# A change to a kernel

A Trainium2 kernel in raw Bass. Each change is traced through the code before it is run; then its result is given, and at the end why.

## The inputs

From the reference program:

~~~python
D_MODEL = 1024
BATCH = 1
SEQ = 256
DEPTH = 1
HEAD_DIM = 64
RWKV_HEADS = 6
RWKV_W = RWKV_HEADS * HEAD_DIM
D_DECAY_LORA = 64
D_AAA_LORA = 64
D_GATE_LORA = 128
RWKV_SPLITS = (RWKV_W, RWKV_W, RWKV_W, D_DECAY_LORA, D_AAA_LORA, D_GATE_LORA)
RWKV_COLS = sum(RWKV_SPLITS)
GN_EPS = 64e-5
NSA_Q_HEADS = 6
NSA_KV_GROUPS = 2
NSA_Q_PER_KV = NSA_Q_HEADS // NSA_KV_GROUPS
NSA_W = NSA_Q_HEADS * HEAD_DIM
NSA_KV_W = NSA_KV_GROUPS * HEAD_DIM
NSA_N_BRANCH = 3
NSA_SPLITS = (NSA_W,) + (NSA_KV_W,) * 6 + (NSA_Q_HEADS * NSA_N_BRANCH,)
NSA_COLS = sum(NSA_SPLITS)
CMP_LEN = 32
CMP_STRIDE = 16
CMP_HIDDEN = 128
SEL_LEN = 64
SEL_TOPK = 16
WINDOW = 512
Q_BLOCK = 64
FORCED_BONUS = 1e3
NEG_INF = -1e30
S5_GROUPS = 16
S5_CH = 16
S5_W = S5_GROUPS * S5_CH
S5_STATE = 64
DT_MIN = 0.001
DT_MAX = 0.1
D_MIX = RWKV_W + NSA_W + S5_W
N_IN = RWKV_COLS + NSA_COLS + S5_W
D_FF = 2816
CONV_W = 3
PLE_DIM = 256
NORM_EPS = 1e-6
DEPTH_2 = 2
N_POOL_LAYERS = DEPTH_2 // 2
ATTN_BLOCK = 128
def setup_inputs(seed=0):
    out = dict(first_inputs(seed))
    for name, value in second_inputs(seed + 1).items():
        if name != "x":
            out[name + "_2"] = value
    return out
def setup_inputs(seed=0):
    import zlib
    import numpy as np
    out = dict(_drawn_inputs(seed))
    spreads = {}
    factors = {'post_mix_norm': 3.738,
     'pre_ffn_norm': 3.498,
     'post_ffn_norm': 4.765,
     'rw_k_k': 7.73,
     'rw_k_a': 4.228,
     'rw_gn_w': 4.828,
     'rw_gn_b': 4.522,
     'cmp_pe_k': 64.0,
     'cmp_pe_v': 8.0,
     's5_lam_re': 64.0,
     's5_lam_im': 25.6,
     's5_log_dt': 26.544,
     's5_b_re': 36.896,
     's5_b_im': 35.752,
     's5_c_re': 36.808,
     's5_c_im': 36.28,
     'conv_b': 3.578,
     'ple_norm': 8.0,
     'ada_b_2': 3.27,
     'norm1_g_2': 7.089,
     'norm2_g_2': 4.892,
     'pool_scale_2': 3.654,
     'kv_norm_g_2': 8.0,
     'kv_ada_b_2': 8.0,
     'ffn_conv_b_2': 8.0}
    for name, (base, spread) in spreads.items():
        noise = np.random.default_rng([zlib.crc32(name.encode()), seed]).standard_normal(out[name].shape)
        drawn = base * np.exp(spread * noise) if base else spread * noise
        out[name] = __import__('jax').numpy.asarray(drawn.astype(out[name].dtype))
    for name, factor in factors.items():
        out[name] = (out[name] * factor).astype(out[name].dtype)
    return out
~~~

## The kernel

This version passes the check below. Parts that the changes do not touch are left out, as marked.

~~~python
import math
from contextlib import ExitStack
import concourse.bass as bass
from concourse import mybir
F32 = mybir.dt.float32
F32R = mybir.dt.float32r
ALU = mybir.AluOpType
ACT = mybir.ActivationFunctionType
AX = mybir.AxisListType
P = 128
T = 256
D = 1024
KT = D // P
FF = 2816
FT = FF // P
HD = 64
BANKS = 8
# ... lines 18 to 20 left out
FAR = 1.0e32
# ... lines 22 to 40 left out
    return sorted(s, reverse=True)
class Ledger:
    def __init__(self, eng, own):
        self.eng, self.own, self.count, self.open = eng, own, {}, {}
    def emit(self, ins, signal=None, value=None):
        signal = signal or self.own
        ins.then_inc(signal, 1)
        self.count[signal.name] = value or self.count.get(signal.name, 0) + 1
        self.open[signal.name] = (signal, self.count[signal.name])
    def settle(self):
        for signal, value in self.open.values():
            self.eng.wait_ge(signal, value)
        self.open = {}
def two_block_kernel(nc, a, out):
    ctx = ExitStack()
    with ctx:
        sems = {}
        def sem(name):
            if name not in sems:
                sems[name] = ctx.enter_context(nc.semaphore(name))
            return sems[name]
        def sb(name, cols, rows=P):
            return ctx.enter_context(nc.sbuf_tensor(name, [rows, cols], F32))
        def shaped(flat, *dims):
            names = "abcdef"[:len(dims)]
            return flat.rearrange(f"p ({' '.join(names)}) -> p {' '.join(names)}", **dict(zip(names, dims)))
        ident = sb("ident", P)
        ones_mean = sb("ones_mean", P)
        head_ones = sb("head_ones", P)
        head_mean = sb("head_mean", P)
        head_center = sb("head_center", P)
        masks = shaped(sb("masks", 6 * P), 6, P)
# ... lines 73 to 89 stand in the diff
        drv = sb("drv", 32)
        cond = sb("cond", KT)
        mod = sb("mod", 112)
        gsc = sb("gsc", 40)
        pT = shaped(sb("pT", 2 * T), 2, T)
        h = shaped(sb("h", KT * T), KT, T)
        rs = sb("rs", 16)
        gn_small = shaped(sb("gn_small", 24), 2, 3, 2, 2)
        HN, ARENA0, ARENA = SLOTS * SLOT, SLOTS * SLOT + 2 * KT * T, 27520
        def place(name, off, dtype, *dims):
            with ExitStack() as brief:
                if off:
                    brief.enter_context(nc.sbuf_tensor(name + "_offset", [P, off], F32))
                flat = brief.enter_context(nc.sbuf_tensor(name, [P, math.prod(dims)], dtype))
# ... lines 104 to 106 left out
        hn = place("hn", HN, F32, KT, T)
        hn_lo = place("hn_lo", HN, F32R, KT, T)
        hn_hi = place("hn_hi", HN + KT * T, F32R, KT, T)
        arena = place("arena", ARENA0, F32, 1, ARENA)[:, 0, :]
        def at(off, *dims):
            n = math.prod(dims)
            assert off + n <= ARENA, (off, dims)
            flat = arena[:, off:off + n]
            return flat if len(dims) == 1 else shaped(flat, *dims)
        def parts(name, off, *dims):
            assert off + math.prod(dims) <= ARENA
            return place(name, ARENA0 + off, F32R, *dims)
        banks = ctx.enter_context(nc.psum_tensor("banks", [P, BANKS, 512], F32))
# ... lines 120 to 171 left out
        HI0 = ARENA - HI_SLOTS * SLOT
        ring_hi = parts("ring_hi", HI0, HI_SLOTS, SLOT)
# ... lines 174 to 186 stand in the diff
        dotok = at(12288, 2, D)
        dst = at(14336, 4, 4)
        hn2 = at(14400, KT, T)
        hn2_lo, hn2_hi = parts("hn2_lo", 14400, KT, T), parts("hn2_hi", 16448, KT, T)
        assert 18496 <= HI0
        outt = at(0, 2, D)
# ... lines 193 to 226 left out
        for name, src in vecs:
# ... lines 228 to 231 left out
        def col(name, i=0):
            return par[:, row0[name] + i:row0[name] + i + 1]
        def cols(name, n, i=0):
            return par[:, row0[name] + i:row0[name] + i + n]
# ... lines 236 to 284 left out
        chunk_landed, chunk_used = {}, {}
        used_at = {}
# ... lines 287 to 293 left out
        def chunk_view(key):
            flat = chunk_flat(key)[0]
            if len(chunk_src[key]) > 1:
                n = chunk_src[key][0].shape[2]
                whole = shaped(flat, KT, 256 // n, n)
                return [whole[:, :, i, :] for i in range(256 // n)]
            return [shaped(flat, *chunk_src[key][0].shape[1:])]
# ... lines 301 to 308 stand in the diff
        free_rank = {}
        def given_back(job):
            if job[0] in ("wd", "xs"):
                i = job[1]
                if i in (1, 3):
                    return (sem("h_ready"), KT) if i == 1 else (sem("x_split"), KT * 4)
                if i == 4:
                    return sem("eb_scaled"), KT
                if i == 9:
                    return sem("hn_ready"), KT
                if i == 7:
                    return sem("x_split"), KT * (9 if job[0] == "wd" else 8)
                return sem("x_split"), KT * {0: 1, 2: 3, 5: 5, 6: 7, 8: 11}[i]
            if job[0] == "ug" and job[1] == 0:
                return sem("act_split"), job[2] + 1
            if job[0] == "uu" and job[1] > 0:
                return sem("act_split"), FT * job[1] + job[2] + 1
            if job[0] == "pg":
                return sem("h_ready"), 2 * KT + job[1] + 1
            if job[0] == "pp":
                return sem("x_split"), KT * 5 + job[1] + 1
            if job[0] == "dt":
                return sem("x_split"), KT * 9 + 2 * job[1] + 2
            if job[0] == "gw":
# ... lines 333 to 339 stand in the diff
            while k < n:
                m = min(n - k, P - (r + k) % P)
                pieces.append((r + k, m, src[k:k + m, :]))
# ... lines 343 to 358 left out
            return KEEP[3] if i == 9 else TM[i]
        @block.tensor
# ... lines 361 to 377 stand in the diff
                    chunk_no[key] = len(chunk_no)
                    landed_count[slot] += 16 * len(chunk_src[key])
                    chunk_landed[key] = (landed[slot], landed_count[slot])
                    if key in early:
                        pe.wait_ge(sem("early_lo"), early.index(key) + 1)
                    elif key in split:
                        split_no[key] = len(split_no)
                        pe.wait_ge(sem("lo_ready"), split_no[key] + 1)
                    else:
                        pe.wait_ge(*chunk_landed[key])
                used_at[key] = job_no[current[0]]
                chunk_used[key] = (psum_ready, used_at[key] + 1)
                if key in split or key in early:
                    k, n = KT if key in early else chunk_src[key][0].shape[1], 0
                    n = chunk_flat(key)[0].shape[1] // k
                    return [shaped(part, k, n) for part in chunk_flat(key)[1:]]
                return chunk_view(key)
            def copied(job):
                pe.wait_ge(*freed(job))
            def mm(o, l, r, start=True, stop=True, **k):
                return nc.tensor.matmul(o, l, r, start=start, stop=stop, **k)
            def close(ins, jobs=1):
                ins.then_inc(psum_ready, jobs)
# ... lines 401 to 421 left out
            def split_tile(job, key, c0, x):
                b = opened(job)
                w = chunk(key)
                for k in range(KT):
                    last = three_passes(b[:, 0:T], [v[:, k, c0:c0 + P] for v in w], [v[:, k, :] for v in x],
                                        k == 0, k == KT - 1)
                close(last)
# ... lines 429 to 436 left out
            def first_tiles(rnd, jobs, x, ks=tuple(range(KT))):
                low, high = x
                todo = []
                for job, key, c0 in jobs:
                    b = opened(job)[:, 0:T]
                    todo.append((b, [v[:, :, c0:c0 + P] for v in chunk(key)]))
                for n, k in enumerate(ks):
                    pe.wait_ge(sem("x_high"), KT * (rnd + 1) + n + 1)
                    for b, (w_lo, w_hi) in todo:
                        mm(b, w_hi[:, k, :], high[:, k, :], start=(n == 0), stop=False)
                        mm(b, w_lo[:, k, :], high[:, k, :], start=False, stop=False)
                for t, (b, (_, w_hi)) in enumerate(todo):
                    for n, k in enumerate(ks):
                        if t == 0:
                            pe.wait_ge(sem("x_split"), KT * (rnd + 1) + n + 1)
                        last = mm(b, w_hi[:, k, :], low[:, k, :], start=False, stop=(n == KT - 1))
                    close(last)
# ... lines 454 to 470 left out
            def projection(rnd, name, key, x, ms=None, ks=tuple(range(KT))):
                tiles = [((name, m), (key, m // 2), 128 * (m % 2)) for m in range(8)]
                first_tiles(rnd, tiles[:4], x, ks)
                for t in tiles[4:7]:
                    split_tile(*t, x)
                if ms is None:
                    split_tile(*tiles[7], x)
                    return
                b = opened(tiles[7][0])
                current_job = current[0]
                b_ms = opened(("ms", ms[0]))
                current[0] = current_job
                mean_square_of(ms[0], b_ms, ms[1], (0, 1, 2, 3, 4, 5))
                w = chunk(tiles[7][1])
                for k in range(KT):
                    last = three_passes(b[:, 0:T], [v[:, k, 128:256] for v in w], [v[:, k, :] for v in x],
                                        k == 0, k == KT - 1)
                close(last)
                mean_square_of(ms[0], b_ms, ms[1], (6, 7))
                if ms[0] != 1:
                    spread(ms[0])
            def mean_square(i, sq):
# ... lines 493 to 523 stand in the diff
                turn(("xT", j), [xtok[:, s, (2 * j + k) * P:(2 * j + k + 1) * P] for k in range(2) for s in range(2)])
            pe.wait_ge(sem("mean_ready"), 1)
            mean_square(0, hn)
# ... lines 527 to 569 left out
            def compressed_hidden():
# ... lines 571 to 574 left out
                for lp in range(16):
                    for x in (0, 1):
                        for i in range(4):
                            v, g = i // 2, i % 2
                            pos = col("pe_v" if v else "pe_k", lp).broadcast_to([P, NCMP])
                            last = mm(b[32 * i:32 * i + NCMP, 0:P], pos if x else kcs[:, 2 * v + g, 2 * lp:2 * lp + 225:16],
                                      w1[v][:, lp, :], start=(lp == x == 0), stop=(lp == 15 and x == 1),
                                      tile_position=(0, 32 * i))
# ... lines 583 to 709 left out
            for s in range(2):
# ... lines 711 to 794 left out
                for c in range(3):
                    for p in range(2):
                        last = mm(b[64 * p:64 * p + 64, c * P:c * P + P], tok4[:, 3, c, p * HD:p * HD + HD],
                                  KEEP[2][:, p, c, :], start=False, stop=False, skip_group_check=True)
                copied(("st", 3 if s == 0 else 6))
                copied(("rt", s))
                for q in range(max(1, 4 * s), 4 * s + 4):
                    for c in range(3):
                        o = c * P + 32 * (q % 4)
                        last = mm(b[:, o:o + 32], ST[:, q - 1, c, :], W[9][:, c, 32 * q:32 * q + 32],
# ... lines 805 to 811 stand in the diff
                b = opened(("gm", c))
                close(mm(b[:, 0:T], head_center[:, :], zs[:, c, :]))
# ... lines 814 to 838 left out
            def ffn(f, first, ms):
                tiles = [((nm, f, 2 * i + x), (nm, f, i), 128 * x) for i in range(FT // 2) for nm in ("ug", "uu")
# ... lines 841 to 844 left out
                for m in range(4):
                    if f == 0 and m == 2:
                        b = opened(("ms", 4))
                        pe.wait_ge(sem("eb_sum"), 1)
                        for s in range(2):
                            last = mm(b[:, s:s + 1], hn[:, 0, s * P:s * P + P], ones_mean[:, 0:1], start=(s == 0),
                                      skip_group_check=True)
# ... lines 852 to 859 left out
                    for c in range(3):
# ... lines 861 to 874 left out
                        if c < 2:
                            last.then_inc(sem("down_used"), 1)
                            down_used[0] += 1
                            chunk_used[key] = (sem("down_used"), down_used[0])
# ... lines 879 to 884 stand in the diff
            ple(6)
            ple(7)
            spread(2)
            ffn(0, 1, (3, sqb))
# ... lines 889 to 904 stand in the diff
                    yield first_tiles(6, [(("dk", c, br, i), ("kv", 4 * br + c), 128 * i) for br in range(2)
                                          for i in range(2)], (hn_lo, hn_hi))
                for br in range(2 if c == 0 else 0, 3):
                    for i in range(2):
                        yield split_tile(("dk", c, br, i), ("kv", 4 * br + c), 128 * i, (hn_lo, hn_hi))
# ... lines 910 to 938 left out
            def dil_turn(i):
# ... lines 940 to 942 left out
                src = dsc[:, i % 2, 0:n * P]
# ... lines 944 to 988 left out
            def take(job):
                eng.wait_ge(psum_ready, job_no[job] + 1)
                return bank_of(job)
# ... lines 992 to 1016 left out
        def _(sp):
# ... lines 1018 to 1023 left out
            for n, key in enumerate(order):
                if n >= SLOTS:
                    sp.wait_ge(*chunk_used[order[n - SLOTS]])
                if n == SLOTS:
                    small_inputs(sp)
                for dst, src in zip(chunk_view(key), chunk_src[key]):
                    sp.dma_start(dst, src).then_inc(landed[n % SLOTS], 16)
# ... lines 1031 to 1037 left out
        def _(pool):
            led = Ledger(pool, sem("pool_own"))
            g = nc.gpsimd
            def keep_if(o, op, base, cm, pattern, fill=0.0, signal=None):
                led.settle()
                led.emit(g.affine_select(out=o, in_=o, compare_op=op, fill=fill, base=base, pattern=pattern,
                                         channel_multiplier=cm), signal)
# ... lines 1045 to 1050 left out
            led.emit(g.memset(ident[:, :], 0.0), sem("ident_ready"))
            keep_if(ident[:, :], ALU.not_equal, 0, 1, [[-1, P]], 1.0, sem("ident_ready"))
            led.emit(g.memset(ones_mean[:, :], 1.0 / D), sem("mean_ready"))
# ... lines 1054 to 1074 left out
            led.emit(g.tensor_tensor(L16M, L16M, L8M, ALU.subtract))
            keep_if(row_ok[:, :], ALU.is_ge, -31, 1, [[P, 2]])
            led.emit(g.memset(shaped(scan_keep[:, :], 8, 32)[:, :, 0], 0.0))
            led.emit(g.iota(dist[:, :, :], pattern=[[P, 2], [-1, T]], base=0, channel_multiplier=1,
                            allow_small_or_imprecise_dtypes=True))
            led.emit(g.iota(cdist[:, :, :], pattern=[[P, 2], [-16, NCMP]], base=-31, channel_multiplier=1,
# ... lines 1081 to 1089 stand in the diff
            led.settle()
            led.emit(g.memset(hid[:, :, :], 0.0))
            led.emit(g.memset(csc[:, :, :, :], 0.0), sem("consts"))
# ... lines 1093 to 1120 left out
            def turned_in(j):
# ... lines 1122 to 1124 left out
                led.emit(g.tensor_tensor(w[:, 2, 1, :], w[:, 0, 1, :], w[:, 1, 0, :], ALU.subtract), sem("s5_in"))
            turned_in(0)
            for j in range(8):
                if j < 7:
                    turned_in(j + 1)
                w = s5w[:, j % 2]
                pool.wait_ge(sem("s5_out"), j + 1)
                if j >= 2:
# ... lines 1133 to 1138 stand in the diff
                    pool.wait_ge(sem("hi_ready"), split_no[key] + 1)
                    led.emit(g.tensor_tensor(low, raw, high.bitcast(F32), ALU.subtract), sem("lo_ready"))
            order = sorted(split_no, key=split_no.get)
# ... lines 1142 to 1167 stand in the diff
            def placed(job):
                modulation_before(job)
                dve.wait_ge(*freed(job))
            def tt(o, x, y, op, signal=None, value=None):
                led.emit(v.tensor_tensor(o, x, y, op), signal, value)
            def ts(o, x, s1, op0, s2=None, op1=ALU.bypass, signal=None, value=None):
                led.emit(v.tensor_scalar(o, x, s1, s2, op0, op1) if s2 is not None else
                         v.tensor_scalar(o, x, s1, None, op0), signal, value)
            def stt(o, x, s, y, op0, op1, signal=None, value=None):
                led.emit(v.scalar_tensor_tensor(out=o, in0=x, scalar=s, in1=y, op0=op0, op1=op1), signal, value)
            def copy(o, x, signal=None, value=None):
                led.emit(v.tensor_copy(o, x), signal, value)
            def rec(o, x, signal=None):
                led.emit(v.reciprocal(o, x), signal)
            settle = led.settle
            MUL, ADD, SUB = ALU.mult, ALU.add, ALU.subtract
            def low_part(n, low, x, high):
# ... lines 1185 to 1190 stand in the diff
                dve.wait_ge(sem("dve_own"), n)
            def norm_scale(i):
                placed(("ms", i))
                rec(rs_of(i)[:, 2:4], rs_of(i)[:, 0:2], sem("rs_small"))
                return take(("wd", i))[:, 0:T], norm_slots(i)
            def scaled_parts(i, gain, rnd, high, low, signal, shift=None, slots=None):
                wide, x = slots or norm_scale(i)
                n = len(x)
                for step in range(KT + n - 1):
# ... lines 1200 to 1204 left out
                    if step >= n - 1:
# ... lines 1206 to 1208 left out
                        if shift is None:
                            tt(low[:, k, :], y, high[:, k, :].bitcast(F32), SUB, sem("x_split"))
# ... lines 1211 to 1217 left out
            def early_low(c):
                raw, low, high = chunk_flat(early[c])
                dve.wait_ge(sem("early_hi"), c + 1)
                tt(low, raw, high.bitcast(F32), SUB, sem("early_lo"))
            early_low(0)
            placed(("ms", 0))
            rec(rs[:, 2:4], rs[:, 0:2], sem("rs_small"))
# ... lines 1225 to 1227 left out
            scaled_parts(0, lambda k: col("pre_mix", k), -1, hn_hi, hn_lo, sem("x_scaled"),
# ... lines 1229 to 1234 left out
            ts(drv[:, 17:20], cols("k_a", 3), -1.0, MUL, 1.0, ADD, signal=sem("derived"))
            dve.wait_ge(sem("later_in"), later_total)
            copy(shaped(dt_wide[0:8, :], 2, HD), dt_rows[0:8, :].unsqueeze(2).broadcast_to([8, 2, HD]), sem("dt_spread"))
            b = take(("par", 1))
            copy(par[:, 384:6 * P + 8], b[:, 0:392], *freed(("par", 1)))
            b = take(("pT",))
            copy(pT[:, :, :], shaped(b, 2, T), *freed(("pT",)))
# ... lines 1242 to 1248 stand in the diff
            dve.wait_ge(sem("s5_dt"), 1)
            tt(z(1), lre, z(0), MUL)
            tt(z(3), lim, z(0), MUL, sem("s5_lr"))
            settle()
            ts(z(4), z(3), 1.0 / (2 * math.pi), MUL, MAGIC, ADD)
# ... lines 1254 to 1266 left out
            ts(z(6), z(6), 3.1415925, ALU.min, -3.1415925, ALU.max, signal=sem("s5_angle"))
# ... lines 1268 to 1299 left out
            for ri, (x, y, op) in enumerate(((0, 1, SUB), (1, 0, ADD))):
# ... lines 1301 to 1305 left out
                for bb in range(2):
                    ts(bdup[:, ri, :, bb, :], bmul[:, ri], block2[:, bb:bb + 1], MUL,
                       signal=sem("b_ready") if ri and bb else None)
# ... lines 1309 to 1316 left out
            for ri in range(2):
                for bb in range(2):
                    last = ri == 1 and bb == 1
                    o = CT[:, ri].rearrange("p f (a b c) -> p f a b c", a=4, b=2)[:, :, :, bb, :]
                    ts(o, pb[:, ri, :, :, bb, :], block2[:, bb:bb + 1], MUL, -1.0 if ri else 1.0, MUL,
                       signal=freed(("cT",))[0] if last else None, value=freed(("cT",))[1] if last else None)
# ... lines 1323 to 1375 left out
            for j in range(8):
# ... lines 1377 to 1381 left out
                if j == 2:
                    b = take(("vc",))
                    for x in range(3):
                        ts(vbd[0:96, :, x, :], shaped(b[0:96, 0:P], 2, HD), block3[0:96, x:x + 1], MUL,
                           signal=freed(("vc",))[0] if x == 2 else None, value=freed(("vc",))[1] if x == 2 else None)
# ... lines 1387 to 1575 left out
            def add_normed_split(i, gain, y, rnd, high, low):
                wide, x = norm_scale(i)
                scaled = []
                for k in range(KT + 2):
# ... lines 1580 to 1587 left out
                    if k >= 2:
                        dve.wait_ge(sem("h_copied"), k - 1)
                        tt(low[:, k - 2, :], x[(k - 2) % 3], high[:, k - 2, :].bitcast(F32), SUB, sem("x_split"))
            def ffn(f):
# ... lines 1592 to 1605 left out
                def act_low(j):
                    dve.wait_ge(sem("act_ready"), FT * f + j + 1)
                    tt(act_lo[:, j, :], in_psum(j), act_hi[:, j, :].bitcast(F32), SUB, sem("act_split"))
# ... lines 1609 to 1640 left out
            scaled_parts(2, lambda k: col("pre_ffn", k), 1, hn_hi, hn_lo, sem("x_scaled"))
            for n, (l, sc, gn) in enumerate(((0, 1, cols("norm1", 8)), (0, 4, cols("norm2", 8)), (2, 1, cols("kv_norm", 8)),
                                             (1, 1, cols("norm1", 8, 8)), (1, 4, cols("norm2", 8, 8)))):
                c0 = 48 * l + 8 * sc
                stt(gsc[:, 8 * n:8 * n + 8], mod[:, c0:c0 + 8], 1.0, gn, ADD, MUL, sem("gains"))
            ffn(0)
            dve.wait_ge(sem("eb_squares"), 4)
            for n in (4, 2, 1):
# ... lines 1649 to 1655 stand in the diff
                                         ALU.bitwise_and))
            settle()
            for br in (1, 2):
                m = bdist[:, br, :, :]
                ts(m, m.bitcast(mybir.dt.int32), 1.0, ALU.min, FAR, MUL)
# ... lines 1661 to 1664 left out
            for k in range(KT):
                stt(eb[:, k, :], eb[:, k, :], col("ple_norm", k), wide, MUL, MUL, sem("eb_scaled"))
# ... lines 1667 to 1670 left out
            for m in range(KT + 1):
                if m < KT:
                    dve.wait_ge(sem("pg_act"), m + 1)
                    g = bank_of(("pg", m))[:, 0:T]
                    stt(g, g, 1.0, eb[:, m, :], ADD, MUL)
                    gated.append((g, led.count["dve_own"]))
                if m:
                    g, n = gated[m - 1]
# ... lines 1679 to 1702 stand in the diff
            settle()
            modulated(6, 1, 5, hn_lo, hn_hi, 24)
            ffn(1)
            settle()
            wide, _ = modulated(7, 2, 6, hn_lo, hn_hi, 96)
            modulated(7, 3, 7, hn2_lo, hn2_hi, 48, slots=(wide, second_slot))
            slopes48 = dilated_slopes(48)
            def dil_bias(i):
                hh, s, u = i // 2, i % 2, i % 2
                nk = P * (s + 1)
                if i >= 2:
                    dve.wait_ge(psum_ready, job_no["dp", i - 2, s] + 1)
# ... lines 1715 to 1724 left out
            def dil_out(i):
                hh, s, u = i // 2, i % 2, i % 2
                if s:
                    b = take(("dp", i, 1))
                    if i >= 2:
                        dve.wait_ge(psum_ready, job_no["dy", i - 2] + 1)
# ... lines 1731 to 1735 left out
                ts(dotok[:, s, HD * hh:HD * hh + HD], b[:, 0:HD], dst[:, i % 4, 2:3], MUL,
                   signal=freed(("dy", i))[0], value=freed(("dy", i))[1])
# ... lines 1738 to 1753 left out
            for k in range(KT):
                stt(hn[:, k, :], h[:, k, :], col("final", k), wide, MUL, MUL, sem("hn_ready"))
            for s in range(2):
                b = take(("fin", 2 * s))
                copy(outt[:, s, 0:512], b, *freed(("fin", 2 * s)))
        @block.scalar
# ... lines 1760 to 1776 stand in the diff
            def reach(job, limit=99):
                sums_before(job)
                while high_done[0] < len(split_order) and limit:
# ... lines 1780 to 1787 left out
                    if n in (0, 2):
                        act_.wait_ge(psum_ready, job_no[home_free] + 1)
                    if n == 1:
                        act_.wait_ge(*freed(("T32", 1, 0)))
                        act_.wait_ge(*freed(("T32", 1, 1)))
                    for x in before:
                        act_.wait_ge(*chunk_used[x])
                    act_.wait_ge(*chunk_landed[key])
                    raw, _, high = chunk_flat(key)
                    af(high, raw, ACT.Identity, sem("hi_ready"))
                    high_done[0] += 1
            def take(job):
                reach(job)
                return take0(job)
            def gone(job):
                reach(job)
                act_.wait_ge(*freed(job))
            def high_part(x_hi, x, **k):
                af(x_hi, x, ACT.Identity, sem("x_high"), **k)
            act_.wait_ge(sem("stage_clear"), 2)
            stage_rows(act_, soon[1::2], sem("soon_in"))
# ... lines 1809 to 1822 left out
            def high_parts(i, n, high, bias=lambda k: None, slots=None):
                x = slots or norm_slots(i)
                for k in range(KT):
                    act_.wait_ge(sem("x_scaled"), KT * n + k + 1)
# ... lines 1827 to 1829 left out
            squares(hn, lambda k: act_.wait_ge(*freed(("xT", k // 2))))
            def early_high(c):
                if c >= 2:
                    act_.wait_ge(*chunk_used[early[c - 2]])
                act_.wait_ge(*chunk_landed[early[c]])
                raw, _, high = chunk_flat(early[c])
                af(high, raw, ACT.Identity, sem("early_hi"))
            stage_rows(act_, later[1::2], sem("later_in"))
            act_.dma_start(dt_rows[0:8, :], a["s5_log_dt"].rearrange("l (j g) -> (l j) g", g=2)).then_inc(sem("later_in"), 16)
# ... lines 1839 to 1842 left out
            af(cond[:, :], cols("c", 8), ACT.Tanh, sem("cond_tanh"), scale=0.5)
            act_.wait_ge(*freed(("par", 1)))
            af(s5v[:, 0, :], cols("log_dt", 8), ACT.Exp, sem("s5_dt"))
            act_.wait_ge(sem("s5_lr"), 1)
            af(s5v[:, 2, :], s5v[:, 1, :], ACT.Exp)
            act_.wait_ge(sem("s5_angle"), 1)
# ... lines 1849 to 1977 left out
            for c in range(3):
                af(zs[:, 3 + c, :], take0(("gm", c))[:, 0:T], ACT.Square, sem("gn_sq"))
# ... lines 1980 to 1987 left out
            for c in range(3):
                act_.wait_ge(sem("mix_rw"), c + 1)
# ... lines 1990 to 1996 left out
            def h_at(n):
                return lambda k: act_.wait_ge(sem("h_ready"), 8 * n + k + 1)
            def modulate(i, n, high, sh, slots=None):
                high_parts(i, n, high, lambda k: mod[:, sh + k:sh + k + 1], slots)
            def ffn(f):
                W0, B0, n = (row0["conv_w"], row0["conv_b"], 44) if f == 0 else \
                    (row0["fconv_w"] + 66 * (f - 1), row0["fconv_b"] + 22 * (f - 1), 22)
                def own(x, j):
                    b = take((("ug", "uu")[x], f, j))
                    if j >= 2:
                        act_.wait_ge(sem("act_ready" if x or f else "gate_act"), FT * f + j - 1)
                    w, bc = W0 + 2 * n + 22 * x + j, B0 + 22 * x + j
                    af(ct[:, j % 2, x, :], b[:, 0:T], ACT.Identity, sem("conv_own"), scale=par[:, w:w + 1],
                       bias=par[:, bc:bc + 1])
                def gated(j):
                    reach(("uu", f, j))
                    t = ct[:, j % 2, 0, :]
                    if f == 0:
                        act_.wait_ge(sem("conv_done"), j + 1)
                        af(bank_of(("ug", f, j))[:, T:2 * T], t, ACT.Gelu_apprx_tanh, sem("gate_act"))
                    else:
                        act_.wait_ge(*freed(("ug", f, j)))
# ... lines 2019 to 2037 left out
            act_.wait_ge(psum_ready, job_no["uu", 0, FT - 1] + 1)
            for k in range(0, KT, 2):
                af(hn[:, k:k + 2, :], eb[:, k:k + 2, :], ACT.Square, sem("eb_squares"))
# ... lines 2041 to 2045 left out
            for k in range(KT):
                act_.wait_ge(sem("h_ready"), 8 + k + 1)
                high_part(hn_hi[:, k, :], x[k % 3])
                af(h[:, k, :], x[k % 3], ACT.Identity, sem("h_copied"))
            for m in range(8):
                b = take(("pg", m))
                af(b[:, 0:T], b[:, 0:T], ACT.Tanh, sem("pg_act"), scale=0.5)
# ... lines 2053 to 2065 stand in the diff
            ffn(1)
            squares(hn, lambda k: gone(("down", 1, k)))
            root(7)
            modulate(7, 4, hn_hi, 96)
            reach(("dk", 0, 2, 0))
            modulate(7, 5, hn2_hi, 48, second_slot)
            def projected(c):
# ... lines 2073 to 2081 left out
                for br in range(3):
                    for i in range(2):
                        b = take(("dq", c, br, i))
                        yield af(dq[:, u, 2 * br + i, :], b[:, 0:T], ACT.Identity, *freed(("dq", c, br, i)),
                                 scale=0.125)
            for _ in projected(0):
                pass
            def dil_exp(i):
# ... lines 2090 to 2092 left out
                act_.wait_ge(sem("dil_max"), i + 1)
# ... lines 2094 to 2096 left out
            for i in range(32):
                b = take(("dp", i, 0))
                if i >= 2:
                    act_.wait_ge(psum_ready, job_no["dy", i - 2] + 1)
# ... lines 2101 to 2142 left out
~~~

## The check

Each version is built for the chip and then run in the instruction-level simulator with its race detector on. The run must end, and the outputs must be finite and agree with the reference within bounds. A version can fail by a data race, a semaphore race, a deadlock, NaN or inf, wrong values, a read of memory that it has not written, or a refusal by the build. The simulator fills memory that was never written with NaN and refuses most reads of bytes that still belong to an earlier tile.

## Change 1, to the kernel above

~~~diff
--- before.py
+++ after.py
@@ -73,17 +73,18 @@
         U8, L8M, L16M, L32M, U32S, U32I = (masks[:, i, :] for i in range(6))
         scan_keep = sb("scan_keep", T)
         dist = shaped(sb("dist", 2 * T), 2, T)
-        late = sb("late", 10 * T)
+        late = sb("late", 11 * T)
         bdist = shaped(late[:, 0:6 * T], 3, 2, T)
-        inv_count = shaped(late[:, 6 * T:10 * T], 4, T)
-        sums = shaped(late[:, 0:1024], 2, 512)
-        cond_wide = shaped(late[:, 1024:1280], KT, 32)
+        BAND0 = P + 16
+        bands = shaped(late[:, 6 * T:6 * T + 4 * (BAND0 + P)], 4, BAND0 + P)
+        sums = late[:, 0:512]
+        cond_pad = shaped(late[:, 512:1016], KT, 63)
+        row_pick = late[:, 1016:1044]
         cdist = shaped(sb("cdist", 30), 2, NCMP)
         cbias = shaped(sb("cbias", 180), 2, 6, NCMP)
         block3 = sb("block3", 3)
         block2 = sb("block2", 2)
         row_ok = sb("row_ok", 2)
-        one_each = sb("one_each", 1)
         par = sb("par", 6 * P + 8)
         dt_rows = sb("dt_rows", 2)
         dt_wide = sb("dt_wide", P)
@@ -174,13 +175,13 @@
         act = at(0, FT, T)
         act_lo, act_hi = parts("act_lo", 0, FT, T), parts("act_hi", 13312, FT, T)
         early_hi = parts("early_hi", M0 + 6144, 2, SLOT)
-        eT_lo = parts("eT_lo", 8192, KT, T)
+        eT_lo, eT_hi = parts("eT_lo", 8192, KT, T), parts("eT_hi", 0, KT, T)
         assert 13312 + FT * T <= HI0
         ct = at(5632, 2, 2, T)
         eT = at(8192, KT, T)
         eb, sqb, yb = at(6656, KT, T), at(8704, KT, T), at(10752, KT, T)
         pu = at(10240, KT, T)
-        pw = at(12288, 2, 2, T)
+        pv = at(12288, 2, D)
         dk, dv, dq = at(0, 2, 6, T), at(3072, 2, 2, 3, T), at(6144, 2, 6, T)
         dsc = at(9216, 2, 3 * T)
         dpt = at(10752, 2, 6, P)
@@ -301,8 +302,9 @@
         job_no = {}
         psum_ready = sem("psum_ready")
         bank_free = [sem(f"bank_free{b}") for b in range(BANKS)]
+        bank_no = {}
         def bank_of(job):
-            return banks[:, job_no[job] % BANKS, :]
+            return banks[:, bank_no[job], :]
         NORM_ORDER = (0, 1, 2, 4, 3, 5, 6, 7, 8, 9)
         def rs_of(i):
             return rs[:, 4:8] if i == 4 else rs[:, 0:4]
@@ -333,7 +335,7 @@
                 return sem("x_split"), KT + 6 + job[1]
             return None
         def freed(job):
-            return given_back(job) or (bank_free[job_no[job] % BANKS], free_rank[job])
+            return given_back(job) or (bank_free[bank_no[job]], free_rank[job])
         pieces = []
         for name, src in vecs:
             r, n, k = row0[name], src.shape[0], 0
@@ -361,17 +363,27 @@
         def _(pe):
             landed_count = [0] * SLOTS
             current = [None]
-            job_list, ranks = [], [0] * BANKS
+            ada_left = list(range(28))
+            last_in, ranks, turn_of = {}, [0] * BANKS, [0]
+            ADA_BANK = BANKS - 1
+            def numbered(job, bank):
+                job_no[job] = len(job_no)
+                bank_no[job], last_in[bank] = bank, job
+                if not given_back(job):
+                    ranks[bank] += 1
+                    free_rank[job] = ranks[bank]
+                current[0] = job
+            def emptied(bank):
+                if bank in last_in:
+                    pe.wait_ge(*freed(last_in[bank]))
             def opened(job):
-                n = job_no[job] = len(job_no)
-                job_list.append(job)
-                if n >= BANKS:
-                    pe.wait_ge(*freed(job_list[n - BANKS]))
-                if not given_back(job):
-                    ranks[n % BANKS] += 1
-                    free_rank[job] = ranks[n % BANKS]
-                current[0] = job
-                return banks[:, n % BANKS, :]
+                if turn_of[0] == ADA_BANK and 0 < len(ada_left) < 28:
+                    turn_of[0] = 0
+                bank = turn_of[0]
+                turn_of[0] = (bank + 1) % BANKS
+                emptied(bank)
+                numbered(job, bank)
+                return banks[:, bank, :]
             def chunk(key):
                 if key not in chunk_no:
                     slot = len(chunk_no) % SLOTS
@@ -493,31 +505,37 @@
                 mean_square_of(i, opened(("ms", i)), sq, tuple(range(KT)))
             def ple(m):
                 tile(("pl", m), ("ple", 0), 128 * m, pT, kts=2)
-            ada_left = list(range(28))
-            ada_open = []
-            def ada_columns():
-                if ada_open:
-                    i = ada_open.pop()
-                    copied(("ada", i))
-                    b = opened(("adc", i))
-                    for m in range(4):
-                        last = mm(b[:, m:m + 1], sums[:, i % 2, m * P:m * P + P], one_each[:, :])
-                    close(last)
+            ada_used = [0]
             def ada(n=1):
                 for _ in range(n):
                     if ada_left:
-                        i = ada_left.pop(0)
+                        i = ada_left[0]
                         if i == 0:
                             pe.wait_ge(sem("cond_ready"), 1)
-                        b = opened(("ada", i))
+                            emptied(ADA_BANK)
+                        if i == 27:
+                            numbered(("adas",), ADA_BANK)
                         for k in range(KT):
-                            w = chunk(("ada", i, k // 4))[0]
+                            key = ("ada", i, k // 4)
+                            w = chunk(key)[0]
                             q = 32 * (k % 4)
-                            last = mm(b[q:q + 32, :], cond_wide[:, k, :], w[:, k % 4, :], start=(k < 4), stop=(k >= 4),
-                                      tile_position=(0, q))
-                        close(last)
-                        ada_columns()
-                        ada_open.append(i)
+                            last = mm(banks[q:q + 32, ADA_BANK, :], cond_pad[:, k, 31 - i:63 - i], w[:, k % 4, :],
+                                      start=(i == 0 and k < 4), stop=(i == 27 and k >= 4), tile_position=(0, q),
+                                      skip_group_check=True)
+                            if k % 4 == 3 and i < 27:
+                                last.then_inc(sem("ada_used"), 1)
+                                ada_used[0] += 1
+                                chunk_used[key] = (sem("ada_used"), ada_used[0])
+                                used_at[key] = len(job_no) - 0.5
+                        if i == 27:
+                            close(last)
+                        ada_left.pop(0)
+            def ada_columns():
+                copied(("adas",))
+                b = opened(("adc",))
+                for m in range(4):
+                    last = mm(b[:, 28 * m:28 * m + 28], sums[:, m * P:m * P + P], row_pick)
+                close(last)
             pe.wait_ge(sem("ident_ready"), 2)
             pe.wait_ge(setup_in, 32)
             for j in range(4):
@@ -805,7 +823,6 @@
                                   start=False, stop=(q == 4 * s + 3), skip_group_check=True)
                 close(last)
             ada(28)
-            ada_columns()
             for s in range(2):
                 copied(("ol", s))
             for c in range(3):
@@ -879,6 +896,7 @@
                             used_at[key] = job_no["down", f, 2 * m] - 0.5
                 mean_square_of(ms[0], b_ms, ms[1], (6, 7))
                 spread(ms[0], f < 2)
+            ada_columns()
             for m in (3, 4, 5):
                 ple(m)
             mean_square(2, hn)
@@ -889,16 +907,40 @@
             projection(2, "pg", "pleg", (hn_lo, hn_hi))
             mean_square(5, hn)
             spread(5)
-            projection(3, "pi", "pin", (hn_lo, hn_hi))
-            for m in range(8):
-                b = opened(("pp", m))
-                w = chunk(("pgrp", 0))[0]
-                for k in range(2):
-                    t = 2 * (m // 2) + k
-                    pe.wait_ge(sem("pooled"), t + 1)
-                    last = mm(b[:, 0:T], w[:, t, (m % 2) * P:(m % 2) * P + P], pu[:, t, :], start=(k == 0), stop=(k == 1))
-                close(last)
-            projection(4, "po", "pout", (eT_lo, hn_hi), (6, hn))
+            def grouped(gq):
+                for i in range(2):
+                    copied(("pi", 2 * gq + i))
+                for s in range(2):
+                    b = opened(("pv", gq, s))
+                    w = chunk(("pgrp", 0))[0]
+                    for k in range(2):
+                        t = 2 * gq + k
+                        last = mm(b[:, 0:T], pu[:, t, s * P:s * P + P], w[:, t, :], start=(k == 0), stop=(k == 1))
+                    close(last)
+            def pooled(gq):
+                for s in range(2):
+                    copied(("pv", gq, s))
+                for m in (2 * gq, 2 * gq + 1):
+                    b = opened(("pp", m))
+                    mm(b[:, 0:BAND0], pv[:, 0, m * P:m * P + P], bands[:, gq, 0:BAND0], stop=False, skip_group_check=True)
+                    close(mm(b[:, P:T], pv[:, 1, m * P:m * P + P], bands[:, gq, BAND0:BAND0 + P], start=False,
+                             skip_group_check=True))
+            tiles = [(("pi", m), ("pin", m // 2), 128 * (m % 2)) for m in range(8)]
+            first_tiles(3, tiles[:4], (hn_lo, hn_hi))
+            split_tile(*tiles[4], (hn_lo, hn_hi))
+            pe.wait_ge(sem("bands_ready"), 1)
+            grouped(0)
+            split_tile(*tiles[5], (hn_lo, hn_hi))
+            grouped(1)
+            pooled(0)
+            split_tile(*tiles[6], (hn_lo, hn_hi))
+            pooled(1)
+            grouped(2)
+            split_tile(*tiles[7], (hn_lo, hn_hi))
+            pooled(2)
+            grouped(3)
+            pooled(3)
+            projection(4, "po", "pout", (eT_lo, eT_hi), (6, hn))
             ffn(1, 5, (7, hn))
             def projections(c):
                 if c == 0:
@@ -1081,9 +1123,9 @@
                             allow_small_or_imprecise_dtypes=True))
             keep_if(dist[:, :, :], ALU.is_ge, 0, 1, [[P, 2], [-1, T]], FAR)
             keep_if(cdist[:, :, :], ALU.is_ge, -31, 1, [[P, 2], [-16, NCMP]], FAR)
-            led.emit(g.memset(one_each[:, :], 0.0))
+            led.emit(g.memset(row_pick, 0.0))
             for q in (0, 32, 64, 96):
-                keep_if(one_each[:, :], ALU.not_equal, -q, 1, [[0, 1]], 1.0)
+                keep_if(row_pick, ALU.not_equal, -q, 1, [[-1, 28]], 1.0)
             led.settle()
             for hh, sl in enumerate(nsa_slopes(6)):
                 led.emit(g.tensor_scalar(cbias[:, :, hh, :], cdist[:, :, :], -sl, None, ALU.mult))
@@ -1133,6 +1175,22 @@
                     pool.wait_ge(psum_ready, job_no["y5", j - 2] + 1)
                 led.emit(g.tensor_tensor(w[:, 4, 0, :], w[:, 0, 0, :], w[:, 1, 1, :], ALU.subtract))
                 led.emit(g.tensor_tensor(w[:, 4, 1, :], w[:, 0, 1, :], w[:, 1, 0, :], ALU.add), sem("s5_states"))
+            for gq in range(4):
+                w = 2 ** (gq + 1)
+                led.emit(g.memset(bands[:, gq, :], 1.0 / w))
+                led.settle()
+                for t in range(w - 1):
+                    led.emit(g.memset(bands[:, gq, t:t + 1], 1.0 / (t + 1)))
+            for gq in range(4):
+                w = 2 ** (gq + 1)
+                for o, n in ((0, BAND0), (BAND0, P)):
+                    keep_if(bands[:, gq, o:o + n], ALU.is_ge, 0, -1, [[1, n]])
+                    keep_if(bands[:, gq, o:o + n], ALU.is_ge, w - 1, 1, [[-1, n]])
+            led.settle()
+            for gq in range(4):
+                for o in (0, BAND0):
+                    led.emit(g.tensor_tensor(bands[:, gq, o:o + P], bands[:, gq, o:o + P], ident[:, :], ALU.subtract),
+                             sem("bands_ready") if gq == 3 and o else None)
             def low_parts(keys):
                 for key in keys:
                     raw, low, high = chunk_flat(key)
@@ -1142,26 +1200,20 @@
             low_parts(order[:10])
             pool.wait_ge(sem("gains"), 5)
             led.emit(g.iota(dint.bitcast(mybir.dt.int32), pattern=[[P, 2], [-1, T]], base=0, channel_multiplier=1))
-            led.emit(g.iota(inv_count[:, :, :], pattern=[[0, 4], [1, T]], base=1, channel_multiplier=0,
-                            allow_small_or_imprecise_dtypes=True))
             led.emit(g.tensor_copy(bdist[:, 0, :, :], dist[:, :, :]))
-            keep_if(bdist[:, 0, :, :], ALU.is_ge, P, -1, [[-P, 2], [1, T]], FAR)
-            for w in range(4):
-                led.emit(g.tensor_scalar(inv_count[:, w, :], inv_count[:, w, :], float(2 ** (w + 1)), None, ALU.min),
-                         sem("late_consts") if w == 3 else None)
+            keep_if(bdist[:, 0, :, :], ALU.is_ge, P, -1, [[-P, 2], [1, T]], FAR, sem("late_consts"))
             low_parts(order[10:])
         @block.vector
         def _(dve):
             led = Ledger(dve, sem("dve_own"))
             v = nc.vector
             take0 = taker(dve)
-            ada_jobs = sorted((n, job) for job, n in job_no.items() if job[0] == "adc")
+            ada_jobs = [("adc",)]
             def modulation_before(job):
-                while ada_jobs and ada_jobs[0][0] < job_no[job]:
-                    aj = ada_jobs.pop(0)[1]
-                    b, i = take0(aj), aj[1]
-                    led.emit(v.tensor_tensor(mod[:, 4 * i:4 * i + 4], b[:, 0:4], cols("ada_b", 4, 4 * i), ALU.add),
-                             *freed(aj))
+                while ada_jobs and job_no[ada_jobs[0]] < job_no[job]:
+                    b = shaped(take0(ada_jobs.pop())[:, 0:112], 4, 28)
+                    led.emit(v.tensor_tensor(mod[:, :].rearrange("p (i m) -> p m i", m=4), b,
+                                             cols("ada_b", 112).rearrange("p (i m) -> p m i", m=4), ALU.add), *freed(("adc",)))
             def take(job):
                 modulation_before(job)
                 return take0(job)
@@ -1185,6 +1237,7 @@
                 dve.wait_ge(sem("x_high"), KT + n + 1)
                 tt(low, x, high.bitcast(F32), SUB, sem("x_split"))
             led.emit(v.memset(stage[:, :, :], 0.0), sem("stage_clear"))
+            led.emit(v.memset(cond_pad[:, :, :], 0.0))
             led.emit(v.memset(eps_col, EPS), sem("stage_clear"))
             led.emit(v.memset(gn_eps_col, GN_EPS))
             def own_done(n):
@@ -1242,7 +1295,7 @@
             dve.wait_ge(sem("cond_tanh"), 1)
             stt(cond[:, :], cond[:, :], 1.0, cols("c", 8), ADD, MUL)
             settle()
-            ts(cond_wide[:, :, :], cond[:, :].unsqueeze(2).broadcast_to([P, KT, 32]), 0.5, MUL, signal=sem("cond_ready"))
+            ts(cond_pad[:, :, 31], cond[:, :], 0.5, MUL, signal=sem("cond_ready"))
             def z(i):
                 return s5v[:, i, :]
             lre, lim = cols("lam_re", 8), cols("lam_im", 8)
@@ -1649,7 +1702,6 @@
                 tt(hn[:, 0:n, :], hn[:, 0:n, :], hn[:, n:2 * n, :], ADD, sem("eb_sum") if n == 1 else None)
                 settle()
             dve.wait_ge(sem("late_consts"), 1)
-            rec(inv_count[:, :, :], inv_count[:, :, :])
             for br, low in ((1, 3), (2, 15)):
                 m = bdist[:, br, :, :]
                 led.emit(v.tensor_scalar(m.bitcast(mybir.dt.int32), dint.bitcast(mybir.dt.int32), low, None,
@@ -1679,24 +1731,22 @@
                     own_done(n)
                     stt(h[:, m - 1, :], g, 0.5, h[:, m - 1, :], MUL, ADD, sem("h_ready"))
             modulated(5, 0, 3, hn_lo, hn_hi, 0)
-            for gq in range(4):
-                for i in range(2):
-                    placed(("pi", 2 * gq + i))
-                src = pu[:, 2 * gq:2 * gq + 2, :]
-                for l in range(gq + 1):
-                    sh, o = 2 ** l, pw[:, l % 2]
-                    copy(o[:, :, 0:sh], src[:, :, 0:sh])
-                    tt(o[:, :, sh:T], src[:, :, sh:T], src[:, :, 0:T - sh], ADD)
-                    settle()
-                    src = o
-                tt(src, src, inv_count[:, gq, :].unsqueeze(1).broadcast_to([P, 2, T]), MUL)
-                settle()
-                for i in range(2):
-                    tt(pu[:, 2 * gq + i, :], src[:, i, :], pu[:, 2 * gq + i, :], SUB, sem("pooled"))
-                settle()
-            for m in range(8):
+            def grouped(gq):
+                b = take(("pv", gq, 1))
+                copy(pv[:, 1, gq * T:gq * T + T], b[:, 0:T], *freed(("pv", gq, 1)))
+            def pooled(m):
                 dve.wait_ge(sem("pp_scaled"), m + 1)
-                low_part(32 + m, eT_lo[:, m, :], bank_of(("pp", m))[:, T:2 * T], hn_hi[:, m, :])
+                low_part(32 + m, eT_lo[:, m, :], bank_of(("pp", m))[:, T:2 * T], eT_hi[:, m, :])
+            grouped(0)
+            grouped(1)
+            for m in range(4):
+                pooled(m)
+            grouped(2)
+            pooled(4)
+            pooled(5)
+            grouped(3)
+            pooled(6)
+            pooled(7)
             for m in range(8):
                 b = take(("po", m))
                 stt(h[:, m, :], b[:, 0:T], mc(0, 2, m), h[:, m, :], MUL, ADD, *freed(("po", m)))
@@ -1760,17 +1810,14 @@
         def _(act_):
             led = Ledger(act_, sem("act_own"))
             take0 = taker(act_)
-            sum_jobs = sorted((n, job) for job, n in job_no.items() if job[0] == "ada")
+            sum_jobs = [("adas",)]
             settle = led.settle
             def af(o, x, func=ACT.Identity, signal=None, value=None, **k):
                 led.emit(nc.scalar.activation(o, x, func, **k), signal, value)
             def sums_before(job):
-                while sum_jobs and sum_jobs[0][0] < job_no[job]:
-                    aj = sum_jobs.pop(0)[1]
-                    b = take0(aj)
-                    if aj[1] >= 2:
-                        act_.wait_ge(psum_ready, job_no["adc", aj[1] - 2] + 1)
-                    af(sums[:, aj[1] % 2, :], b, ACT.Identity, *freed(aj))
+                while sum_jobs and job_no[sum_jobs[0]] < job_no[job]:
+                    aj = sum_jobs.pop()
+                    af(sums, take0(aj), ACT.Identity, *freed(aj))
             split_order = sorted(split_no, key=split_no.get)
             chunk_order = sorted(chunk_no, key=chunk_no.get)
             high_done = [0]
@@ -2053,13 +2100,33 @@
             squares(hn, h_at(2))
             root(5)
             modulate(5, 2, hn_hi, 0)
-            for m in range(8):
+            def pool_in(m):
                 b = take(("pi", m))
                 af(pu[:, m, :], b[:, 0:T], ACT.Identity, *freed(("pi", m)))
-            for m in range(8):
+            def grouped(gq):
+                b = take(("pv", gq, 0))
+                af(pv[:, 0, gq * T:gq * T + T], b[:, 0:T], ACT.Identity, *freed(("pv", gq, 0)))
+            def pooled(m):
                 b = take(("pp", m))
-                high_part(hn_hi[:, m, :], b[:, 0:T], scale=col("pool_scale", m))
+                high_part(eT_hi[:, m, :], b[:, 0:T], scale=col("pool_scale", m))
                 af(b[:, T:2 * T], b[:, 0:T], ACT.Identity, sem("pp_scaled"), scale=col("pool_scale", m))
+            for m in range(5):
+                pool_in(m)
+            grouped(0)
+            pool_in(5)
+            grouped(1)
+            for m in (0, 1):
+                pooled(m)
+            pool_in(6)
+            for m in (2, 3):
+                pooled(m)
+            grouped(2)
+            pool_in(7)
+            for m in (4, 5):
+                pooled(m)
+            grouped(3)
+            for m in (6, 7):
+                pooled(m)
             squares(hn, lambda k: gone(("po", k)))
             root(6)
             modulate(6, 3, hn_hi, 24)
~~~

### Trace

1. Hunks in order.
 - `late` grows to 11T. `bands`, a one-slot `sums`, `cond_pad` and `row_pick` are carved from it; `inv_count`, `cond_wide` and `one_each` go.
 - Arena: new `eT_hi` at 0; `pv` (2 x 1024) replaces `pw` at 12288.
 - `bank_no` replaces `job_no % BANKS`; `opened` skips bank 7 while ada is under way.
 - `ada` accumulates 28 trips in bank 7 and closes one job, `adas`; new semaphore `ada_used`; one `adc` job.
 - `ada_columns` moves to just before `ple(3)`.
 - PE pooling: `grouped` and `pooled`, interleaved with the `pi` tiles.
 - Pool: `row_pick`, `bands` with semaphore `bands_ready`; `late_consts` moves.
 - DVE and ACT: consumers of `adas`, `adc`, `pv` and `pp`.

2. Layout of `late`, in columns: `bdist` 0..1536, `sums` 0..512, `cond_pad` 512..1016 (8 x 63 = 504), `row_pick` 1016..1044, `bands` 1536..2624 (4 x 272 = 1088), limit 2816. `bands` meets no other printed view. The three small views lie under `bdist`. Pool writes `bdist[:, 0]` only after `pool.wait_ge(sem("gains"), 5)`. Gains read `mod`, which DVE writes after `adc` closes, and `adc` is the last PE read of `sums`, `row_pick` and, by program order, `cond_pad`. DVE writes branches 1 and 2 after `late_consts`. No overlap in time. Growth is 1 KiB per partition; the full total cannot be formed.

3. Ada arithmetic. `cond_pad[:, k, 31 - i:63 - i]` is 32 wide and holds column 31 at position i. For i=0 the window is 31..63, for i=13 it is 18..50, for i=27 it is 4..36. So trip i adds into row q+i and adds zero to the other rows. Start is set for i=0, k=0..3, once in each quadrant q. By the Trainium skill's PSUM page `first_mm` clears the bank on the written quadrants only, so the four starts do not disturb each other; k=4..7 and later trips accumulate. Rows 28..31 become finite zeros.
 Are the zeros written? `led.emit(v.memset(cond_pad...` precedes `settle()` and the `ts` into column 31, whose `cond_ready` PE awaits. Yes.

4. Does another job enter bank 7 meanwhile? At i=0 `emptied(ADA_BANK)` waits for its last owner; `ada_left.pop(0)` then leaves 27, so `opened` sends turn 7 to 0. At i=27 `numbered(("adas",), ADA_BANK)` gives it the next rank, one `close` follows, and the list empties. The next owner of bank 7 waits on `freed(("adas",))`. Psum_ready numbering stays aligned, because trips 0..26 neither number nor close a job. Where the first `ada()` call stands is left out, so whether bank 7's owner can be freed there is not printed.

5. Weight chunks. For i<27 the last matmul of each half (k=3, 7) increments `ada_used`, and `chunk_used[key]` is overwritten with that count: i=0 gives 1 and 2, i=26 gives 53 and 54. The skill's TensorE page states that matmuls start and complete in program order, so a count covers all earlier reads of that slot. At i=27 both halves fall back to psum_ready of `adas`. Consistent.

6. Could ACT fail to empty bank 7 before `gm`, which uses `take0` and skips `sums_before`? In the old program `copied(("ada", 27))` stood in `ada_columns()` straight after `ada(28)`, so PE could not reach `gm` before ACT had passed a reach for a job numbered above `ada` 27. The new `adas` takes the place of that job in the numbering, and the ACT calls are unedited there. The same call triggers it.

7. `adc`. `row_pick` is 1 where row = q+i, from base -q, multiplier 1, pattern -1. Output column 28m+i is the sum of four quadrant rows for channel 128m+p. Later starts in the bank clear bits, not data, and nothing accumulates afterwards. DVE views it as (4, 28) and writes `mod` as `p (i m) -> p m i`: column 4i+m, as before. Pool's `led.settle()` follows the `row_pick` fills and precedes `consts`; the PE wait on `consts` is in lines left out.

8. Is `mod` ready when `gsc` reads it on DVE? `ms` 2 is numbered after `adc`, so `placed(("ms", 2))` runs the add at the latest. Then `rec(..., sem("rs_small"))` runs, PE spreads, and DVE takes `wd` 2. Eight scaled columns follow. ACT's `x_high` waits on DVE's `x_scaled`, and DVE waits on `x_high`. DVE is strict FIFO with increments on completion, so the add has landed. PE needs the bank of `adc` only eight opens later: pl3, pl4, pl5, ms2, pl6, pl7 and the first `xs` job of norm 2 come first. No cycle.

9. Bands. For gq=3, w=16: columns 0..14 become 1/(t+1), the rest 1/16. The selects keep j>=p and j-p<=15. Source token 127 reaches column 142, inside 144. The second part has 1/16 everywhere, right for t>=128. Subtracting `ident` at columns 0..127 of each part gives mean minus input. Every select settles first. PE waits for `bands_ready` = 1, on the eighth subtract alone. Each Q7 runs its share in FIFO order and an instruction completes when all eight cores are done, so the earlier seven are complete too.

10. Pooling algebra. `grouped` forms token-by-channel `pu` transposed times `w[:, t, :]`, summed over two channel tiles; `pooled` applies the band on the token axis. The two maps act on different axes and commute. For `pp`, the first matmul covers 0..143 with start; the second covers 128..255 without. Columns 128..143 have bits set and add; 144..255 were cleared and are overwritten. That is the wanted sum.

11. Queue order. PE: pi0-4, pv0, pi5, pv1, pp0-1, pi6, pp2-3, pv2, pi7, pp4-5, pv3, pp6-7. ACT takes pi0-4, pv00, pi5, pv10, pp0-1, pi6, pp2-3, pv20, pi7, pp4-5, pv30, pp6-7. DVE takes pv01, pv11, pp0-3, pv21, pp4-5, pv31, pp6-7. Both follow job order, so each bank wait looks back to a job whose consumer is not behind a later one. `grouped(3)` awaits pi6 and pi7, both opened. Both halves of `pv` are awaited in `pooled`.

12. Counts. `first_tiles(4)` waits x_high 41..48; ACT's eight `high_part` calls supply them; `low_part(32 + m)` waits 8+32+m+1 = 41+m, and `given_back` for `pp` names x_split 41+m. Agree.

13. Why `eT_hi`: PE still reads `hn_hi` in tiles 5..7 while ACT produces `pp` high parts, and these now go to arena 0..2048. The old occupant `act_lo` was read by ffn(0)'s down matmuls, before `pp` in PE order. `pv` 12288..14336 overlaps `yb` and the start of `act_hi`; `act_hi`'s PE reads are likewise past, and `yb` is already overlapped by `pu`. Next writers come in ffn(1), after the `po` matmuls.

14. Chunk order: `pgrp` is now numbered before `pin` 3. SP follows `chunk_no`, and `chunk_used[pgrp]` ends at the last `pv` job, so its slot is held long enough. ACT's look-ahead rule is left out.

15. Weighing: no printed line fails. The riskiest new access is the long-lived accumulation in bank 7 beside rotating jobs, closed by `if turn_of[0] == ADA_BANK and 0 < len(ada_left) < 28` with the wait on its last owner. The remaining exposure is a stall at the unprinted first `ada()` call, with seven banks in rotation after it. The forecast is a pass.

Verdict before the run: it passes the check (chance of passing: 77 in 100).

### Result

The version passed the check.

## Why change 1 passed

A near version deadlocked:

~~~text
DeadlockException: Deadlock detected!
simulate(): machine quiescent with 43 timeline(s) still parked — deadlock:
  core 0 I-11641: parked on SemWait { wait: SyncWait { sync_type: semaphore, id: 100, ant_name: Some("psum_ready"), wait_mode: sem_ge_imm, wait_value: Some(357), wait_reg: None }, receive_overhead_ns: 0 }
  core 0 I-12367: parked on SemWait { wait: SyncWait { sync_type: semaphore, id: 160, ant_name: Some("hi_ready"), wait_mode: sem_ge_imm, wait_value: Some(51), wait_reg: None }, receive_overhead_ns: 35 }
[cut]
~~~

From that version to this one:

~~~diff
--- before.py
+++ after.py
@@ -1732,10 +1732,20 @@
                     stt(h[:, m - 1, :], g, 0.5, h[:, m - 1, :], MUL, ADD, sem("h_ready"))
             modulated(5, 0, 3, hn_lo, hn_hi, 0)
-            for gq in range(4):
+            def grouped(gq):
                 b = take(("pv", gq, 1))
                 copy(pv[:, 1, gq * T:gq * T + T], b[:, 0:T], *freed(("pv", gq, 1)))
-            for m in range(8):
+            def pooled(m):
                 dve.wait_ge(sem("pp_scaled"), m + 1)
                 low_part(32 + m, eT_lo[:, m, :], bank_of(("pp", m))[:, T:2 * T], eT_hi[:, m, :])
+            grouped(0)
+            grouped(1)
+            for m in range(4):
+                pooled(m)
+            grouped(2)
+            pooled(4)
+            pooled(5)
+            grouped(3)
+            pooled(6)
+            pooled(7)
             for m in range(8):
                 b = take(("po", m))
~~~

The weakest point is the order in which DVE drains PSUM during pooling. `given_back` frees the bank of `("pp", m)` by `x_split` at `KT * 5 + job[1] + 1`, which DVE raises in `pooled(m)`. With ada finished, all eight banks rotate.

From pp0, PE opens pp0, pp1, pi6, pp2, pp3, the two pv2 jobs, pi7, then pp4. That is the eighth open after pp0, so pp4 waits for pp0's bank.

The near version ran DVE's four `pv` copies first. The last, `take(("pv", gq, 1))` with gq 3, waits on `psum_ready` for a job PE opens after pp4 and pp5. PE cannot open pp4 until DVE has run `pooled(0)`, which stood behind that copy: a cycle. That copy would park on `psum_ready`, but so would ACT's take of pp4, and SP also waits on `psum_ready` through `chunk_used`; the `hi_ready` wait of 51 is likely downstream. The message names neither engine nor job.

Here DVE calls `pooled(0)` to `pooled(3)` after `grouped(1)`, before `grouped(2)`, and keeps PE's order afterwards. The deciding rule comes from the code: a bank is reopened only after its previous job is freed, and each queue runs its waits in order.

On a chip. No chip run of this version is shown, and a pass in the simulator leaves that open.

The trace in hindsight. The forecast was right. Step 11 decided it: it listed the PE, ACT and DVE orders and found DVE following job order, although it did not count the eight opens from pp0 to pp4. One detail of step 13 is false: ACT takes pp0 only after PE has closed it, and PE runs tile 5 before pp0, so only tiles 6 and 7 still read `hn_hi` while ACT writes the `pp` high parts. The need for `eT_hi` stands.

Steps 4, 7 and 14 named left-out lines: the first `ada()` call, PE's wait on `consts`, and ACT's look-ahead. Step 6 argued partly from unedited ACT calls. For this run the result settles the open doubt about a stall at the first `ada()` call. It also shows that the SBUF total, which step 2 could not form, fits.

To carry over. When a change interleaves jobs over rotating PSUM banks, count the opens until a bank comes round again, and check that the engine freeing it has no earlier wait on a job opened after that point.
